# A change to a kernel

A Trainium2 kernel in Tile. Each change is traced through the code before it is run; then its result is given, and at the end why.

## The inputs

From the reference program:

~~~python
D_MODEL = 4096
BATCH = 1
SEQ = 256
DEPTH = 1
CHUNK = 64
W_A = 4096
H_A = 16
BW_A = W_A // H_A
CONV_W = 4
LRU_C = 8.0
W_B = 4096
G_B = 16
DG_B = W_B // G_B
SPATIAL = 128
MIX = W_A + W_B
IN_COLS = 2 * W_A + 3 * W_B
EPS = 1e-6
kernel_name = "hybrid_rglru_gmlp_parallel_heads"
_drawn_inputs = setup_inputs
def setup_inputs(seed: int = 0) -> dict:
    key = jax.random.key(seed)
    ks = jax.random.split(key, 16)
    f32 = jnp.float32
    x = jax.random.normal(ks[0], (BATCH, SEQ, D_MODEL), f32)
    norm_g = 1.0 + 0.1 * jax.random.normal(ks[1], (DEPTH, D_MODEL), f32)
    w_in = jax.random.normal(ks[2], (DEPTH, D_MODEL, IN_COLS), f32) * D_MODEL ** -0.5
    conv_w = jax.random.normal(ks[3], (DEPTH, CONV_W, W_A), f32) * CONV_W ** -0.5
    conv_b = 0.01 * jax.random.normal(ks[4], (DEPTH, W_A), f32)
    w_gate_a = jax.random.normal(ks[5], (DEPTH, H_A, BW_A, BW_A), f32) * BW_A ** -0.5
    b_gate_a = 0.01 * jax.random.normal(ks[6], (DEPTH, H_A, BW_A), f32)
    w_gate_x = jax.random.normal(ks[7], (DEPTH, H_A, BW_A, BW_A), f32) * BW_A ** -0.5
    b_gate_x = 0.01 * jax.random.normal(ks[8], (DEPTH, H_A, BW_A), f32)
    u0 = jax.random.uniform(ks[9], (DEPTH, W_A), f32, minval=0.9, maxval=0.999)
    a0 = u0 ** (1.0 / LRU_C)
    lru_lambda = jnp.log(a0) - jnp.log1p(-a0)
    ln_v_g = 1.0 + 0.1 * jax.random.normal(ks[10], (DEPTH, W_B), f32)
    ln_v_b = 0.01 * jax.random.normal(ks[11], (DEPTH, W_B), f32)
    w_spatial = 0.5 * jax.random.normal(ks[12], (DEPTH, G_B, SPATIAL, SPATIAL), f32) * SPATIAL ** -0.5
    b_spatial = 1.0 + 0.1 * jax.random.normal(ks[13], (DEPTH, G_B, SPATIAL), f32)
    w_out = jax.random.normal(ks[14], (DEPTH, MIX, D_MODEL), f32) * MIX ** -0.5
    final_g = 1.0 + 0.1 * jax.random.normal(ks[15], (D_MODEL,), f32)
    return {"x": x, "norm_g": norm_g, "w_in": w_in, "conv_w": conv_w, "conv_b": conv_b,
            "w_gate_a": w_gate_a, "b_gate_a": b_gate_a, "w_gate_x": w_gate_x, "b_gate_x": b_gate_x,
            "lru_lambda": lru_lambda, "ln_v_g": ln_v_g, "ln_v_b": ln_v_b,
            "w_spatial": w_spatial, "b_spatial": b_spatial, "w_out": w_out, "final_g": final_g}
def setup_inputs(seed=0):
    import zlib
    import numpy as np
    out = dict(_drawn_inputs(seed))
    spreads = {}
    factors = {'conv_b': 3.766, 'b_gate_a': 64.0, 'b_gate_x': 64.0, 'ln_v_g': 5.115, 'ln_v_b': 58.885}
    for name, (base, spread) in spreads.items():
        noise = np.random.default_rng([zlib.crc32(name.encode()), seed]).standard_normal(out[name].shape)
        drawn = base * np.exp(spread * noise) if base else spread * noise
        out[name] = __import__('jax').numpy.asarray(drawn.astype(out[name].dtype))
    for name, factor in factors.items():
        out[name] = (out[name] * factor).astype(out[name].dtype)
    return out
~~~

## The kernel

This version passes the check below. Lines that stand in the diff are not repeated here, as marked.

~~~python
from contextlib import ExitStack
import concourse.bass as bass
import concourse.tile as tile
from concourse import mybir
from concourse._compat import with_exitstack
F32 = mybir.dt.float32
F32R = mybir.dt.float32r
AF = mybir.ActivationFunctionType
ALU = mybir.AluOpType
PSUM = bass.MemoryType.PSUM
P = 128
# ... lines 12 to 37 stand in the diff
    acc = const.tile([P, 2, D], F32, name="acc")
    prm = const.tile([P, 9, KT], F32, name="prm")
    ones = const.tile([P, P], F32, name="ones")
# ... lines 41 to 64 stand in the diff
        nc.vector.tensor_tensor(y, dst, dst, op=ALU.mult)
        nc.vector.tensor_tensor(y, y, var, op=ALU.mult)
        nc.vector.tensor_scalar(y, y, -0.5, 1.5, op0=ALU.mult, op1=ALU.add)
        nc.vector.tensor_tensor(dst, dst, y, op=ALU.mult)
    bctx = ExitStack()
    bconst = bctx.enter_context(tc.tile_pool(name="bconst", bufs=1))
# ... lines 71 to 127 stand in the diff
                    cs = slice(c * P, (c + 1) * P)
                    nc.tensor.matmul(
# ... lines 130 to 166 stand in the diff
                    ms = slice(m * P, (m + 1) * P)
# ... lines 168 to 323 stand in the diff
    import concourse.bacc as bacc
    from concourse.bass_utils import run_bass_kernel_spmd
    def arr(a):
        return np.ascontiguousarray(a)
# ... lines 328 to 346 stand in the diff
    args = [nc.dram_tensor(f"in_{n}", a.shape, mybir.dt.from_np(a.dtype), kind="ExternalInput").ap() for n, a in ins.items()]
    args.append(nc.dram_tensor("out_0", (S, D), F32, kind="ExternalOutput").ap())
    with tile.TileContext(nc) as tc:
        hybrid_trunk(tc, *args)
    r = run_bass_kernel_spmd(nc, [{f"in_{n}": a for n, a in ins.items()}], core_ids=[0])
    return np.asarray(r.results[0]["out_0"]).reshape(1, S, D)
~~~

## The check

Each version is built for the chip and then run in the instruction-level simulator with its race detector on. The run must end, and the outputs must be finite and agree with the reference within bounds. A version can fail by a data race, a semaphore race, a deadlock, NaN or inf, wrong values, a read of memory that it has not written, or a refusal by the build. The simulator fills memory that was never written with NaN and refuses most reads of bytes that still belong to an earlier tile. Tile gives a tile its slot at its first write; tiles of one tag take their slots in the order in which the code first writes them, while other ready work may be reordered; a deadlock over slots is found when the kernel is built.

## Change 1, to the kernel above

~~~diff
--- before.py
+++ after.py
@@ -12,26 +12,23 @@
 D = 4096
 S = 256
 KT = D // P
-NU = 16
 EPS = 1e-6
-X_A, G_A, U_B, V_B, G_B = (i * 4096 for i in range(5))
+X_A, G_A, U_B, G_B = 0, 16, 32, 48
+AHEAD = 3
 N_G, C_W, C_B, B_A, B_X, LAM = 0, 1, 5, 6, 7, 8
 @with_exitstack
-def hybrid_trunk(ctx: ExitStack, tc: tile.TileContext, x, xt, par, w_in, w_ga, w_gx, ln_g, ln_b, ws_t, b_sp, w_out, f_g, out):
+def hybrid_trunk(ctx: ExitStack, tc: tile.TileContext, x, xt, par, w_p, w_v, w_g, ln_g, ln_b, ws_t, b_sp, w_o, f_g, out):
     nc = tc.nc
-    w_in_v = w_in.rearrange("(k p) e -> p k e", p=P)
-    w_out_v = w_out.rearrange("(k p) d -> p k d", p=P)
     xt_v = xt.rearrange("(k p) t -> p k t", p=P)
     x_v = x.rearrange("(m p) d -> p m d", p=P)
     out_v = out.rearrange("(m p) d -> p m d", p=P)
     const = ctx.enter_context(tc.tile_pool(name="const", bufs=1))
     wraw = ctx.enter_context(tc.tile_pool(name="wraw", bufs=4))
-    whi = ctx.enter_context(tc.tile_pool(name="whi", bufs=3))
-    wlo = ctx.enter_context(tc.tile_pool(name="wlo", bufs=3))
-    mixp = ctx.enter_context(tc.tile_pool(name="mixp", bufs=2))
+    whi = ctx.enter_context(tc.tile_pool(name="whi", bufs=AHEAD + 1))
+    wlo = ctx.enter_context(tc.tile_pool(name="wlo", bufs=AHEAD + 1))
+    mixp = ctx.enter_context(tc.tile_pool(name="mixp", bufs=1))
     pj = ctx.enter_context(tc.tile_pool(name="pj", bufs=2, space=PSUM))
-    po = ctx.enter_context(tc.tile_pool(name="po", bufs=2, space=PSUM))
-    pg = ctx.enter_context(tc.tile_pool(name="pg", bufs=2, space=PSUM))
+    po = ctx.enter_context(tc.tile_pool(name="po", bufs=4, space=PSUM))
     xctx = ExitStack()
     xpool = xctx.enter_context(tc.tile_pool(name="xpool", bufs=1, side="right"))
     xs = xpool.tile([P, KT, 2, S], F32R, name="xs")
@@ -41,24 +38,70 @@
     rstd_bc = const.tile([P, S], F32, name="rstd_bc")
     rstd_tok = const.tile([P, 2], F32, name="rstd_tok")
     sp4 = const.tile([P, KT], F32, name="sp4")
-    nc.sync.dma_start(prm, par)
-    nc.vector.memset(ones, 1.0)
+    nc.scalar.dma_start(prm, par[:, 0 : 9 * KT].rearrange("p (r k) -> p r k", r=9))
+    nc.gpsimd.memset(ones, 1.0)
     def prm_col(which, k):
         return prm[:, which, k : k + 1]
-    def split(hi, lo, src):
+    def split(hi, lo, src, sub=nc.vector):
         nc.scalar.copy(hi, src)
-        nc.vector.tensor_tensor(lo, src, hi.bitcast(F32), op=ALU.subtract)
-    def weights(src, kt, n):
-        raw = wraw.tile([P, kt, n], F32, tag="raw", name="raw")
-        nc.sync.dma_start(raw, src)
-        hi = whi.tile([P, kt, n], F32R, tag="hi", name="hi")
-        lo = wlo.tile([P, kt, n], F32R, tag="lo", name="lo")
-        split(hi, lo, raw)
+        sub.tensor_tensor(lo, src, hi.bitcast(F32), op=ALU.subtract)
+    plan = [("v", n, q) for n in range(8) for q in range(16)]
+    def plan_p(block):
+        return [("p", block, q) for q in range(8)]
+    def plan_o(e):
+        return [("o", 2 * e + q, n) for n in range(8) for q in range(2)]
+    for e in range(8):
+        plan += plan_p(U_B + 2 * e) + plan_p(U_B + 2 * e + 1) + plan_p(G_B + 2 * e) + plan_p(G_B + 2 * e + 1)
+        plan += plan_o(8 + e - 1) if e else []
+    for e in range(8):
+        plan += plan_p(X_A + 2 * e) + plan_p(X_A + 2 * e + 1) + plan_p(G_A + 2 * e) + plan_p(G_A + 2 * e + 1)
+        plan += [("g", 2 * e, 0), ("g", 2 * e + 1, 0)] + plan_o(e - 1 if e else 15)
+    plan += [("o", 14, n) for n in range(8)]
+    sources = {"v": w_v, "p": w_p, "g": w_g, "o": w_o}
+    ready, todo = [], []
+    issued = [0]
+    def load_split(key, hi_pool, lo_pool, hi_tag, sub=nc.vector, parts=1):
+        shape = [P, 4, S] if key[0] in "pg" else [P, 2, 512]
+        src = sources[key[0]]
+        src = src[key[1]] if key[0] == "g" else src[key[1], key[2]]
+        raw = wraw.tile(shape, F32, tag="raw", name="raw")
+        hi = hi_pool.tile(shape, F32R, tag=hi_tag + "hi", name="hi")
+        lo = lo_pool.tile(shape, F32R, tag=hi_tag + "lo", name="lo")
+        step = shape[1] // parts
+        for i in range(0, shape[1], step):
+            nc.sync.dma_start(raw[:, i : i + step, :], src[:, i : i + step, :])
+        for i in range(0, shape[1], step):
+            split(hi[:, i : i + step, :], lo[:, i : i + step, :], raw[:, i : i + step, :], sub)
         return hi, lo
-    def rsqrt_mean(dst, ssum, work, n, name):
+    def load_x(q, parts):
+        raw = wraw.tile([P, 4, S], F32, tag="raw", name="raw")
+        step = 4 // parts
+        for i in range(0, 4, step):
+            nc.sync.dma_start(raw[:, i : i + step, :], xt_v[:, 4 * q + i : 4 * q + i + step, :])
+        for j in range(4):
+            k = 4 * q + j
+            nc.scalar.activation(xs[:, k, 0, :], raw[:, j, :], AF.Copy, scale=prm_col(N_G, k))
+            nc.vector.scalar_tensor_tensor(
+                xs[:, k, 1, :], raw[:, j, :], prm_col(N_G, k), xs[:, k, 0, :].bitcast(F32), op0=ALU.mult, op1=ALU.subtract
+            )
+    def take(*key):
+        assert plan[issued[0] - len(ready)] == key, (plan[issued[0] - len(ready)], key)
+        while issued[0] < len(plan) and len(ready) <= AHEAD:
+            nxt = plan[issued[0]]
+            if nxt[:2] == ("v", 0) and nxt[2] % 2 == 0:
+                load_x(nxt[2] // 2, 2 if nxt[2] == 0 else 1)
+            ready.append(load_split(nxt, whi, wlo, "", parts=2 if nxt == ("v", 0, 0) else 1))
+            issued[0] += 1
+        return ready.pop(0)
+    def work(n=2):
+        for _ in range(min(n, len(todo))):
+            todo.pop(0)()
+    def flush():
+        work(len(todo))
+    def rsqrt_mean(dst, ssum, pool, n, name):
         w = list(dst.shape)
-        var = work.tile(w, F32, tag="rs_var", name=f"rs_var_{name}")
-        y = work.tile(w, F32, tag="rs_y", name=f"rs_y_{name}")
+        var = pool.tile(w, F32, tag="rs_var", name=f"rs_var_{name}")
+        y = pool.tile(w, F32, tag="rs_y", name=f"rs_y_{name}")
         nc.vector.tensor_scalar(var, ssum, 1.0 / n, EPS, op0=ALU.mult, op1=ALU.add)
         nc.scalar.activation(y, var, AF.Sqrt)
         nc.vector.reciprocal(dst, y)
@@ -71,57 +114,56 @@
     head = ExitStack()
     hp = head.enter_context(tc.tile_pool(name="hp", bufs=1))
     hp2 = head.enter_context(tc.tile_pool(name="hp2", bufs=2))
-    sqs = hp.tile([P, 4, S], F32, name="sqs")
-    for q in range(KT // 4):
-        raw = wraw.tile([P, 4, S], F32, tag="raw", name="raw")
-        nc.sync.dma_start(raw, xt_v[:, 4 * q : 4 * q + 4, :])
-        for j in range(4):
-            k = 4 * q + j
-            nc.scalar.activation(xs[:, k, 0, :], raw[:, j, :], AF.Copy, scale=prm_col(N_G, k))
-            nc.vector.scalar_tensor_tensor(
-                xs[:, k, 1, :], raw[:, j, :], prm_col(N_G, k), xs[:, k, 0, :].bitcast(F32), op0=ALU.mult, op1=ALU.subtract
-            )
-        if q == 0:
-            nc.scalar.square(sqs, raw)
-        else:
-            sq = hp2.tile([P, 4, S], F32, name="sq")
-            nc.scalar.square(sq, raw)
-            nc.gpsimd.tensor_tensor(sqs, sqs, sq, op=ALU.add)
-    def row_scale():
-        s2 = hp.tile([P, 2, S], F32, name="s2")
-        s1 = hp.tile([P, S], F32, name="s1")
-        nc.vector.tensor_tensor(s2, sqs[:, 0:2, :], sqs[:, 2:4, :], op=ALU.add)
-        nc.vector.tensor_tensor(s1, s2[:, 0, :], s2[:, 1, :], op=ALU.add)
-        pb = pg.tile([P, 512], F32, tag="pg", name="pb")
-        nc.tensor.matmul(pb[:, :S], lhsT=ones, rhs=s1, start=True, stop=True)
-        pt = pg.tile([P, 512], F32, tag="pg", name="pt")
-        for m in range(2):
-            nc.tensor.matmul(pt[:, m : m + 1], lhsT=s1[:, m * P : (m + 1) * P], rhs=ones[:, 0:1], start=True, stop=True)
-        rsqrt_mean(rstd_bc, pb[:, :S], hp, D, "bc")
-        rsqrt_mean(rstd_tok, pt[:, 0:2], hp2, D, "tok")
+    eye = hp.tile([P, P], F32, name="eye")
+    xsq = hp.tile([P, 2, 8], F32, name="xsq")
+    def queue_row_scale():
+        def square(m, n):
+            t = hp2.tile([P, 512], F32, tag="junk", name="junk")
+            nc.scalar.activation(t, acc[:, m, n * 512 : (n + 1) * 512], AF.Square, accum_out=xsq[:, m, n : n + 1])
+        def scale():
+            tot = hp.tile([P, 2], F32, name="tot")
+            nc.vector.tensor_reduce(tot, xsq, axis=mybir.AxisListType.X, op=ALU.add)
+            rsqrt_mean(rstd_tok, tot, hp2, D, "tok")
+            pb = po.tile([P, 512], F32, tag="po", name="pb")
+            for m in range(2):
+                diag = hp2.tile([P, P], F32, tag="diag", name="diag")
+                nc.vector.tensor_scalar(diag, eye, rstd_tok[:, m : m + 1], None, op0=ALU.mult)
+                nc.tensor.matmul(pb[:, m * P : (m + 1) * P], lhsT=ones, rhs=diag, start=True, stop=True)
+            nc.scalar.copy(rstd_bc, pb[:, 0:S])
+        for n in range(8):
+            for m in range(2):
+                todo.append(lambda m=m, n=n: square(m, n))
+        todo.append(scale)
+    def queue_softplus():
         lam = prm[:, LAM, :]
         s = hp.tile([P, KT], F32, name="sp_s")
         z = hp.tile([P, KT], F32, name="sp_z")
         z2 = hp.tile([P, KT], F32, name="sp_z2")
         pl = hp.tile([P, KT], F32, name="sp_pl")
-        nc.scalar.activation(s, lam, AF.Abs)
-        nc.scalar.activation(s, s, AF.Sigmoid, scale=-1.0)
-        nc.vector.tensor_scalar(z, s, -1.0, 2.0, op0=ALU.mult, op1=ALU.add)
-        nc.vector.reciprocal(z, z)
-        nc.vector.tensor_tensor(z, z, s, op=ALU.mult)
-        nc.vector.tensor_tensor(z2, z, z, op=ALU.mult)
-        nc.vector.tensor_scalar(pl, z2, 1.0 / 17, 1.0 / 15, op0=ALU.mult, op1=ALU.add)
-        for c in (13, 11, 9, 7, 5, 3, 1):
+        def first():
+            nc.scalar.activation(s, lam, AF.Abs)
+            nc.scalar.activation(s, s, AF.Sigmoid, scale=-1.0)
+            nc.vector.tensor_scalar(z, s, -1.0, 2.0, op0=ALU.mult, op1=ALU.add)
+            nc.vector.reciprocal(z, z)
+            nc.vector.tensor_tensor(z, z, s, op=ALU.mult)
+            nc.vector.tensor_tensor(z2, z, z, op=ALU.mult)
+            nc.vector.tensor_scalar(pl, z2, 1.0 / 17, 1.0 / 15, op0=ALU.mult, op1=ALU.add)
+        def term(c):
             nc.vector.tensor_tensor(pl, pl, z2, op=ALU.mult)
             nc.vector.tensor_scalar(pl, pl, 1.0 / c, None, op0=ALU.add)
-        nc.vector.tensor_tensor(pl, pl, z, op=ALU.mult)
-        nc.vector.tensor_scalar(z, lam, -1.0, 0.0, op0=ALU.mult, op1=ALU.max)
-        nc.vector.scalar_tensor_tensor(pl, pl, 2.0, z, op0=ALU.mult, op1=ALU.add)
-        nc.vector.tensor_scalar(sp4, pl, 4.0, None, op0=ALU.mult)
-    def project(col0):
+        def final():
+            nc.vector.tensor_tensor(pl, pl, z, op=ALU.mult)
+            nc.vector.tensor_scalar(z, lam, -1.0, 0.0, op0=ALU.mult, op1=ALU.max)
+            nc.vector.scalar_tensor_tensor(pl, pl, 2.0, z, op0=ALU.mult, op1=ALU.add)
+            nc.vector.tensor_scalar(sp4, pl, 4.0, None, op0=ALU.mult)
+        todo.append(first)
+        for c in (13, 11, 9, 7, 5, 3, 1):
+            todo.append(lambda c=c: term(c))
+        todo.append(final)
+    def project(block):
         ps = pj.tile([P, 2, 512], F32, tag="pj", name="ps")
         for q in range(KT // 4):
-            hi, lo = weights(w_in_v[:, 4 * q : 4 * q + 4, col0 : col0 + S], 4, S)
+            hi, lo = take("p", block, q)
             for c in range(2):
                 for j in range(4):
                     k = 4 * q + j
@@ -130,37 +172,54 @@
                         ps[:, c, :], lhsT=hi[:, j, cs], rhs=xs[:, k, :, :].rearrange("p h t -> p (h t)"), start=k == 0, stop=False
                     )
                     nc.tensor.matmul(ps[:, c, 0:S], lhsT=lo[:, j, cs], rhs=xs[:, k, 0, :], start=False, stop=k == KT - 1)
+            work()
         return ps
-    def collect(dst, ps, work):
-        t = work.tile([P, 2, S], F32, tag="ev", name="ev")
+    def collect(dst, ps, pool, tag):
+        t = pool.tile([P, 2, S], F32, tag=tag, name="ev")
         nc.scalar.copy(t, ps[:, :, S:])
         nc.vector.tensor_tensor(t, ps[:, :, 0:S], t, op=ALU.add)
         nc.gpsimd.tensor_tensor(dst, t, rstd_bc.unsqueeze(1).broadcast_to([P, 2, S]), op=ALU.mult)
-    def out_project(e, mix, last=False):
+    def out_step(ps, mix, k, chunk, j, m, start, stop):
+        hi, lo = chunk
+        ms = slice(m * P, (m + 1) * P)
+        nc.tensor.matmul(ps, lhsT=mix[:, k, 0, ms], rhs=hi[:, j, :], start=start, stop=False)
+        nc.tensor.matmul(ps, lhsT=mix[:, k, 0, ms], rhs=lo[:, j, :], start=False, stop=False)
+        nc.tensor.matmul(ps, lhsT=mix[:, k, 1, ms], rhs=hi[:, j, :], start=False, stop=stop)
+    def add_out(ps, m, n):
+        ns = slice(n * 512, (n + 1) * 512)
+        nc.vector.tensor_tensor(acc[:, m, ns], ps, acc[:, m, ns], op=ALU.add)
+    def out_project(e, mix, extra=None):
         for n in range(8):
-            ns = slice(n * 512, (n + 1) * 512)
-            w = [weights(w_out_v[:, 4 * e + 2 * q : 4 * e + 2 * q + 2, ns], 2, 512) for q in range(2)]
+            ps = [po.tile([P, 512], F32, tag="po", name="po_t") for _ in range(2)]
+            for q in range(2):
+                chunk = take("o", 2 * e + q, n)
+                for m in range(2):
+                    for j in range(2):
+                        out_step(ps[m], mix, 2 * q + j, chunk, j, m, q + j == 0, q + j == 2)
+                work()
             for m in range(2):
-                ms = slice(m * P, (m + 1) * P)
-                ps = po.tile([P, 512], F32, tag="po", name="po_t")
-                for k in range(4):
-                    hi, lo = w[k // 2]
-                    nc.tensor.matmul(ps, lhsT=mix[:, k, 0, ms], rhs=hi[:, k % 2, :], start=k == 0, stop=False)
-                    nc.tensor.matmul(ps, lhsT=mix[:, k, 0, ms], rhs=lo[:, k % 2, :], start=False, stop=False)
-                    nc.tensor.matmul(ps, lhsT=mix[:, k, 1, ms], rhs=hi[:, k % 2, :], start=False, stop=k == 3)
-                nc.vector.tensor_tensor(acc[:, m, ns], ps, acc[:, m, ns], op=ALU.add)
-                if last:
-                    sqt = fin.tile([P, 512], F32, tag="sqt", name="sqt")
-                    nc.scalar.activation(sqt, acc[:, m, ns], AF.Square, accum_out=ssq[:, m, n : n + 1])
+                add_out(ps[m], m, n)
+            if extra is not None:
+                extra(n)
     v = bconst.tile([P, 2, D], F32, name="v")
     stats = bconst.tile([P, 2, 8, 6], F32, name="stats")
     mv = bconst.tile([P, 2, 2], F32, name="mv")
     rv = bconst.tile([P, 2], F32, name="rv")
+    def queue_v(n, ps):
+        def one(m):
+            ns = slice(n * 512, (n + 1) * 512)
+            nc.scalar.activation(v[:, m, ns], ps[:, m, :], AF.Gelu, scale=rstd_tok[:, m : m + 1])
+            nc.vector.bn_stats(stats[:, m, n, :], v[:, m, ns])
+        todo.append(lambda: one(0))
+        todo.append(lambda: one(1))
+    def v_stats():
+        for m in range(2):
+            nc.vector.bn_aggr(mv[:, m, :], stats[:, m, :, :])
+        rsqrt_mean(rv, mv[:, :, 1], bconst, 1.0, "ln")
     for n in range(8):
-        ns = slice(n * 512, (n + 1) * 512)
         ps = pj.tile([P, 2, 512], F32, tag="pj", name="ps")
         for q in range(KT // 2):
-            hi, lo = weights(w_in_v[:, 2 * q : 2 * q + 2, V_B + n * 512 : V_B + (n + 1) * 512], 2, 512)
+            hi, lo = take("v", n, q)
             for j in range(2):
                 k = 2 * q + j
                 for m in range(2):
@@ -168,156 +227,232 @@
                     nc.tensor.matmul(ps[:, m, :], lhsT=xs[:, k, 0, ms], rhs=hi[:, j, :], start=k == 0, stop=False)
                     nc.tensor.matmul(ps[:, m, :], lhsT=xs[:, k, 0, ms], rhs=lo[:, j, :], start=False, stop=False)
                     nc.tensor.matmul(ps[:, m, :], lhsT=xs[:, k, 1, ms], rhs=hi[:, j, :], start=False, stop=k == KT - 1)
+            if n == 0 and q >= 12:
+                i = q - 12
+                nc.sync.dma_start(acc[:, :, i * 1024 : (i + 1) * 1024], x_v[:, :, i * 1024 : (i + 1) * 1024])
+            if n > 0:
+                work()
         if n == 0:
-            row_scale()
-        for m in range(2):
-            nc.scalar.activation(v[:, m, ns], ps[:, m, :], AF.Gelu, scale=rstd_tok[:, m : m + 1])
-            nc.vector.bn_stats(stats[:, m, n, :], v[:, m, ns])
-        if n == 4:
-            nc.sync.dma_start(acc, x_v)
-    for m in range(2):
-        nc.vector.bn_aggr(mv[:, m, :], stats[:, m, :, :])
-    rsqrt_mean(rv, mv[:, :, 1], hp2, 1.0, "ln")
+            nc.sync.dma_start(eye, par[:, 9 * KT :])
+            queue_row_scale()
+        queue_v(n, ps)
+        if n == 1:
+            queue_softplus()
+    todo.append(v_stats)
+    flush()
     head.close()
     b1 = bctx.enter_context(tc.tile_pool(name="b1", bufs=1))
     b2 = bctx.enter_context(tc.tile_pool(name="b2", bufs=2))
     pending = None
-    for e in range(8):
-        cs = slice(e * 512, (e + 1) * 512)
-        gain = b1.tile([P, 512], F32, name="gain")
-        nc.sync.dma_start(gain, ln_g[:, cs].partition_broadcast(P))
-        shift = b1.tile([P, 512], F32, name="shift")
-        nc.sync.dma_start(shift, ln_b[:, cs].partition_broadcast(P))
-        ws = b1.tile([P, 2, P], F32, name="ws")
+    def load_spatial(e):
+        ws = b2.tile([P, 2, P], F32, name="ws")
         nc.sync.dma_start(ws, ws_t[2 * e : 2 * e + 2].rearrange("g j i -> j g i"))
-        bs = b1.tile([P, 2, P], F32, name="bs")
+        bs = b2.tile([P, 2, P], F32, name="bs")
         nc.sync.dma_start(bs, b_sp[:, 2 * e * P : (2 * e + 2) * P].rearrange("o (g i) -> o g i", g=2).partition_broadcast(P))
         nc.gpsimd.memset(ws[64:128, :, 0:64], 0.0)
+        return ws, bs
+    def normalise(h):
+        cs = slice(h * S, (h + 1) * S)
+        gain = b1.tile([P, S], F32, name="gain")
+        nc.sync.dma_start(gain, ln_g[:, cs].partition_broadcast(P))
+        shift = b1.tile([P, S], F32, name="shift")
+        nc.sync.dma_start(shift, ln_b[:, cs].partition_broadcast(P))
         for m in range(2):
             nc.vector.tensor_scalar(
                 v[:, m, cs], v[:, m, cs], mv[:, m, 0:1], rv[:, m : m + 1], op0=ALU.subtract, op1=ALU.mult
             )
             nc.gpsimd.tensor_tensor(v[:, m, cs], v[:, m, cs], gain, op=ALU.mult)
             nc.gpsimd.tensor_tensor(v[:, m, cs], v[:, m, cs], shift, op=ALU.add)
-        mix = mixp.tile([P, 4, 2, S], F32R, tag="mix", name="mix")
-        u, gb = [], []
-        for i in range(2):
-            t = b2.tile([P, 2, S], F32, name="u")
-            collect(t, project(U_B + (2 * e + i) * S), b1)
-            nc.scalar.activation(t, t, AF.Gelu)
-            u.append(t)
-        for i in range(2):
-            t = b2.tile([P, 2, S], F32, name="gb")
-            collect(t, project(G_B + (2 * e + i) * S), b1)
-            sg = b1.tile([P, 2, S], F32, name="sg")
+    def queue_u(t, ps):
+        todo.append(lambda: collect(t, ps, b2, "tmp"))
+        todo.append(lambda: nc.scalar.activation(t, t, AF.Gelu))
+    def queue_silu(t, ps, pool, tag):
+        def silu():
+            sg = pool.tile([P, 2, S], F32, tag=tag, name="sg")
             nc.scalar.activation(sg, t, AF.Sigmoid)
             nc.gpsimd.tensor_tensor(t, t, sg, op=ALU.mult)
-            gb.append(t)
-        for i in range(2):
-            pm = pg.tile([P, 2, 2, P], F32, tag="pg", name="pm")
+        todo.append(lambda: collect(t, ps, pool, tag))
+        todo.append(silu)
+    def queue_mix(i, mix, pm, bs, u, gb):
+        s = []
+        def one():
+            s.append(b2.tile([P, 4, P], F32, tag="tmp", name="s"))
+            nc.vector.tensor_tensor(
+                s[0], pm.rearrange("p d n t -> p (d n) t"), bs[:, i, :].unsqueeze(1).broadcast_to([P, 4, P]), op=ALU.add
+            )
+            sv = s[0].rearrange("p (d n) t -> p d (n t)", d=2)
+            nc.gpsimd.tensor_tensor(sv, u, sv, op=ALU.mult)
+            nc.gpsimd.tensor_tensor(sv, sv, gb, op=ALU.mult)
+        def two():
+            sv = s[0].rearrange("p (d n) t -> p d (n t)", d=2)
+            split(mix[:, 2 * i : 2 * i + 2, 0, :], mix[:, 2 * i : 2 * i + 2, 1, :], sv)
+        todo.append(one)
+        todo.append(two)
+    for e in range(8):
+        ws, bs = load_spatial(e)
+        todo.append(lambda e=e: normalise(2 * e))
+        todo.append(lambda e=e: normalise(2 * e + 1))
+        u = [b2.tile([P, 2, S], F32, name="u") for _ in range(2)]
+        for i in range(2):
+            queue_u(u[i], project(U_B + 2 * e + i))
+        gb = [b2.tile([P, 2, S], F32, name="gb") for _ in range(2)]
+        for i in range(2):
+            queue_silu(gb[i], project(G_B + 2 * e + i), b2, "tmp")
+        pms = []
+        for i in range(2):
+            pm = po.tile([P, 2, 2, P], F32, tag="po", name="pm")
             for d in range(2):
                 c0 = (2 * e + i) * S + d * P
                 for n in range(2):
                     nc.tensor.matmul(pm[:, d, n, :], lhsT=v[:, n, c0 : c0 + P], rhs=ws[:, i, :], start=True, stop=True)
-            s = b1.tile([P, 4, P], F32, name="s")
-            nc.vector.tensor_tensor(
-                s, pm.rearrange("p d n t -> p (d n) t"), bs[:, i, :].unsqueeze(1).broadcast_to([P, 4, P]), op=ALU.add
-            )
-            sv = s.rearrange("p (d n) t -> p d (n t)", d=2)
-            nc.gpsimd.tensor_tensor(sv, u[i], sv, op=ALU.mult)
-            nc.gpsimd.tensor_tensor(sv, sv, gb[i], op=ALU.mult)
-            split(mix[:, 2 * i : 2 * i + 2, 0, :], mix[:, 2 * i : 2 * i + 2, 1, :], sv)
+            pms.append(pm)
         if pending is not None:
             out_project(*pending)
-        pending = (16 // 2 + e, mix)
+            flush()
+        mix = mixp.tile([P, 4, 2, S], F32R, tag="mix", name="mix")
+        for i in range(2):
+            queue_mix(i, mix, pms[i], bs, u[i], gb[i])
+        pending = (8 + e, mix)
+    flush()
     bctx.close()
+    mixa = ctx.enter_context(tc.tile_pool(name="mixa", bufs=1))
     a1 = ctx.enter_context(tc.tile_pool(name="a1", bufs=1))
     a2 = ctx.enter_context(tc.tile_pool(name="a2", bufs=2))
     ssq = a1.tile([P, 2, 8], F32, name="ssq")
+    def queue_conv(h, ps, y, yh, yl):
+        xp = a2.tile([P, 2, S + 3], F32, name="xp")
+        def conv(c):
+            k = 2 * h + c
+            nc.vector.tensor_scalar(
+                y[:, c, :], xp[:, c, 0:S], prm_col(C_W, k), prm_col(C_B, k), op0=ALU.mult, op1=ALU.add
+            )
+            for tap in range(1, 4):
+                nc.vector.scalar_tensor_tensor(
+                    y[:, c, :], xp[:, c, tap : tap + S], prm_col(C_W + tap, k), y[:, c, :], op0=ALU.mult, op1=ALU.add
+                )
+        def one():
+            nc.gpsimd.memset(xp[:, :, 0:3], 0.0)
+            collect(xp[:, :, 3:], ps, a2, "tmp")
+        todo.append(one)
+        todo.append(lambda: conv(0))
+        todo.append(lambda: conv(1))
+        todo.append(lambda: split(yh, yl, y))
+    def gate_products(h, yh, yl):
+        gh, gl = take("g", h, 0)
+        both = []
+        for w in range(2):
+            ps = po.tile([P, 2, S], F32, tag="po", name="pgate")
+            for c in range(2):
+                cs = slice(c * P, (c + 1) * P)
+                for k in range(2):
+                    nc.tensor.matmul(ps[:, c, :], lhsT=gh[:, 2 * w + k, cs], rhs=yh[:, k, :], start=k == 0, stop=False)
+                    nc.tensor.matmul(ps[:, c, :], lhsT=gh[:, 2 * w + k, cs], rhs=yl[:, k, :], start=False, stop=False)
+                    nc.tensor.matmul(ps[:, c, :], lhsT=gl[:, 2 * w + k, cs], rhs=yh[:, k, :], start=False, stop=k == 1)
+            both.append(ps)
+        return both
+    def gate_values(h, both):
+        gate = []
+        for ps, bias, nm in zip(both, (B_A, B_X), "ri"):
+            o = a2.tile([P, 2, S], F32, name=f"gate_{nm}")
+            for c in range(2):
+                nc.scalar.activation(o[:, c, :], ps[:, c, :], AF.Sigmoid, bias=prm_col(bias, 2 * h + c))
+            gate.append(o)
+        for c in range(2):
+            nc.scalar.activation(gate[0][:, c, :], gate[0][:, c, :], AF.Tanh, scale=sp4[:, 2 * h + c : 2 * h + c + 1])
+        return gate
+    def queue_scan(i, y, r, gi, g, mix):
+        rec = a2.tile([P, 2, S], F32, name="rec")
+        sq2 = a2.tile([P, 2, S], F32, name="sq2")
+        def one(c):
+            nc.vector.tensor_scalar(rec[:, c, :], r[:, c, :], 1.0, None, op0=ALU.add)
+            nc.vector.reciprocal(rec[:, c, :], rec[:, c, :])
+        def two():
+            nc.gpsimd.tensor_tensor(gi, gi, y, op=ALU.mult)
+            nc.gpsimd.tensor_tensor(gi, gi, rec, op=ALU.mult)
+            nc.vector.tensor_scalar(r, r, -1.0, 1.0, op0=ALU.mult, op1=ALU.add)
+        def three():
+            nc.gpsimd.tensor_tensor(gi, gi, sq2, op=ALU.mult)
+            nc.vector.tensor_tensor(r, r, rec, op=ALU.mult)
+        def four():
+            for c in range(2):
+                nc.vector.tensor_tensor_scan(sq2[:, c, :], r[:, c, :], gi[:, c, :], 0.0, op0=ALU.mult, op1=ALU.add)
+        def five():
+            nc.gpsimd.tensor_tensor(g, g, sq2, op=ALU.mult)
+        def six():
+            split(mix[:, 2 * i : 2 * i + 2, 0, :], mix[:, 2 * i : 2 * i + 2, 1, :], g)
+        return sq2, [lambda: one(0), lambda: one(1), two, three, four, five, six]
+    res = []
+    def resident(n):
+        res.append(load_split(("o", 15, n), resp, resp, f"r{n}", sub=nc.gpsimd))
     for e in range(8):
-        mix = mixp.tile([P, 4, 2, S], F32R, tag="mix", name="mix")
-        ys, yhs, yls, gs = [], [], [], []
-        for i in range(2):
-            h = 2 * e + i
-            xp = a1.tile([P, 2, S + 3], F32, name="xp")
-            nc.gpsimd.memset(xp[:, :, 0:3], 0.0)
-            collect(xp[:, :, 3:], project(X_A + h * S), a1)
+        ys = []
+        for i in range(2):
             y = a2.tile([P, 2, S], F32, name="y")
-            for c in range(2):
-                k = 2 * h + c
-                nc.vector.tensor_scalar(
-                    y[:, c, :], xp[:, c, 0:S], prm_col(C_W, k), prm_col(C_B, k), op0=ALU.mult, op1=ALU.add
-                )
-                for tap in range(1, 4):
-                    nc.vector.scalar_tensor_tensor(
-                        y[:, c, :], xp[:, c, tap : tap + S], prm_col(C_W + tap, k), y[:, c, :], op0=ALU.mult, op1=ALU.add
-                    )
             yh = a2.tile([P, 2, S], F32R, name="yh")
             yl = a2.tile([P, 2, S], F32R, name="yl")
-            split(yh, yl, y)
-            ys.append(y), yhs.append(yh), yls.append(yl)
-        for i in range(2):
-            t = a2.tile([P, 2, S], F32, name="ga")
-            collect(t, project(G_A + (2 * e + i) * S), a1)
-            gs.append(t)
-        for i in range(2):
-            h = 2 * e + i
-            y, yh, yl, g = ys[i], yhs[i], yls[i], gs[i]
-            gate = []
-            for w, bias, nm in ((w_ga, B_A, "r"), (w_gx, B_X, "i")):
-                gr = a1.tile([P, 2, S], F32, name="gw")
-                nc.sync.dma_start(gr, w[h].rearrange("(k p) j -> p k j", p=P))
-                gh = a1.tile([P, 2, S], F32R, name="gwh")
-                gl = a1.tile([P, 2, S], F32R, name="gwl")
-                split(gh, gl, gr)
-                ps = pg.tile([P, 2, S], F32, tag="pg", name="pgate")
-                for c in range(2):
-                    cs = slice(c * P, (c + 1) * P)
-                    for k in range(2):
-                        nc.tensor.matmul(ps[:, c, :], lhsT=gh[:, k, cs], rhs=yh[:, k, :], start=k == 0, stop=False)
-                        nc.tensor.matmul(ps[:, c, :], lhsT=gh[:, k, cs], rhs=yl[:, k, :], start=False, stop=False)
-                        nc.tensor.matmul(ps[:, c, :], lhsT=gl[:, k, cs], rhs=yh[:, k, :], start=False, stop=k == 1)
-                o = a1.tile([P, 2, S], F32, name=f"gate_{nm}")
-                for c in range(2):
-                    nc.scalar.activation(o[:, c, :], ps[:, c, :], AF.Sigmoid, bias=prm_col(bias, 2 * h + c))
-                gate.append(o)
-            r, gi = gate
-            sg = a1.tile([P, 2, S], F32, name="sga")
-            nc.scalar.activation(sg, g, AF.Sigmoid)
-            nc.gpsimd.tensor_tensor(g, g, sg, op=ALU.mult)
-            for c in range(2):
-                nc.scalar.activation(r[:, c, :], r[:, c, :], AF.Tanh, scale=sp4[:, 2 * h + c : 2 * h + c + 1])
-            rec = a1.tile([P, 2, S], F32, name="rec")
-            nc.vector.tensor_scalar(rec, r, 1.0, None, op0=ALU.add)
-            nc.vector.reciprocal(rec, rec)
-            sq2 = a1.tile([P, 2, S], F32, name="sq2")
-            nc.scalar.activation(sq2, r, AF.Sqrt, scale=4.0)
-            nc.vector.tensor_scalar(r, r, -1.0, 1.0, op0=ALU.mult, op1=ALU.add)
-            nc.vector.tensor_tensor(r, r, rec, op=ALU.mult)
-            nc.gpsimd.tensor_tensor(gi, gi, y, op=ALU.mult)
-            nc.gpsimd.tensor_tensor(gi, gi, rec, op=ALU.mult)
-            nc.gpsimd.tensor_tensor(gi, gi, sq2, op=ALU.mult)
-            for c in range(2):
-                nc.vector.tensor_tensor_scan(sq2[:, c, :], r[:, c, :], gi[:, c, :], 0.0, op0=ALU.mult, op1=ALU.add)
-            nc.vector.tensor_tensor(g, g, sq2, op=ALU.mult)
-            split(mix[:, 2 * i : 2 * i + 2, 0, :], mix[:, 2 * i : 2 * i + 2, 1, :], g)
-        out_project(*pending)
+            queue_conv(2 * e + i, project(X_A + 2 * e + i), y, yh, yl)
+            ys.append((y, yh, yl))
+        gs = []
+        for i in range(2):
+            g = a2.tile([P, 2, S], F32, name="ga")
+            queue_silu(g, project(G_A + 2 * e + i), a2, "tmp")
+            gs.append(g)
+        flush()
+        both = [gate_products(2 * e + i, *ys[i][1:]) for i in range(2)]
+        mix = (mixp if e % 2 else mixa).tile([P, 4, 2, S], F32R, tag="mix", name="mix")
+        gates = [gate_values(2 * e + i, both[i]) for i in range(2)]
+        steps = []
+        for i in range(2):
+            sq2, st = queue_scan(i, ys[i][0], *gates[i], gs[i], mix)
+            nc.scalar.activation(sq2, gates[i][0], AF.Sqrt, scale=4.0)
+            steps.append(st)
+        for pair in zip(*steps):
+            todo.extend(pair)
+        if e == 7:
+            xctx.close()
+            resp = ctx.enter_context(tc.tile_pool(name="resp", bufs=1, side="right"))
+            fin = ctx.enter_context(tc.tile_pool(name="fin", bufs=2))
+            fin1 = ctx.enter_context(tc.tile_pool(name="fin1", bufs=1))
+            fg = fin1.tile([P, D], F32, name="fg")
+            nc.sync.dma_start(fg, f_g.partition_broadcast(P))
+        out_project(*pending, extra=None if e < 7 else lambda n: resident(n - 4) if n >= 4 else None)
+        flush()
         pending = (e, mix)
-    xctx.close()
-    fin = ctx.enter_context(tc.tile_pool(name="fin", bufs=2, side="right"))
-    fin1 = ctx.enter_context(tc.tile_pool(name="fin1", bufs=1, side="right"))
-    fg = fin1.tile([P, D], F32, name="fg")
-    nc.sync.dma_start(fg, f_g.partition_broadcast(P))
-    out_project(*pending, last=True)
+    for n in range(8):
+        ps = [po.tile([P, 512], F32, tag="po", name="po_t") for _ in range(2)]
+        chunk = take("o", 14, n)
+        for m in range(2):
+            for j in range(2):
+                out_step(ps[m], mix, j, chunk, j, m, j == 0, j == 1)
+        for m in range(2):
+            add_out(ps[m], m, n)
+        if n % 2 == 0:
+            resident(4 + n // 2)
     for m in range(2):
+        for n in range(8):
+            ns = slice(n * 512, (n + 1) * 512)
+            ps = po.tile([P, 512], F32, tag="po", name="po_t")
+            for j in range(2):
+                out_step(ps, mix, 2 + j, res[n], j, m, j == 0, j == 1)
+            add_out(ps, m, n)
+            t = fin.tile([P, 512], F32, tag="sqt", name="sqt")
+            nc.scalar.activation(t, acc[:, m, ns], AF.Square, accum_out=ssq[:, m, n : n + 1])
+            (nc.vector if n == 7 else nc.gpsimd).tensor_tensor(acc[:, m, ns], acc[:, m, ns], fg[:, ns], op=ALU.mult)
+            work()
         tot = a2.tile([P, 1], F32, name="tot")
         rs = a2.tile([P, 1], F32, name="rs")
         nc.vector.tensor_reduce(tot, ssq[:, m, :], axis=mybir.AxisListType.X, op=ALU.add)
         rsqrt_mean(rs, tot, a2, D, f"out{m}")
+        def finish(m, n, rs, vector):
+            ns = slice(n * 512, (n + 1) * 512)
+            if vector:
+                nc.vector.tensor_scalar(acc[:, m, ns], acc[:, m, ns], rs, None, op0=ALU.mult)
+            else:
+                nc.scalar.mul(acc[:, m, ns], acc[:, m, ns], rs)
+            nc.sync.dma_start(out_v[:, m, ns], acc[:, m, ns])
         for n in range(8):
-            ns = slice(n * 512, (n + 1) * 512)
-            nc.vector.scalar_tensor_tensor(acc[:, m, ns], acc[:, m, ns], rs, fg[:, ns], op0=ALU.mult, op1=ALU.mult)
-            nc.sync.dma_start(out_v[:, m, ns], acc[:, m, ns])
+            todo.append(lambda m=m, n=n, rs=rs: finish(m, n, rs, m and n % 2))
+    flush()
 def kernel(x, norm_g, w_in, conv_w, conv_b, w_gate_a, b_gate_a, w_gate_x, b_gate_x, lru_lambda, ln_v_g, ln_v_b,
            w_spatial, b_spatial, w_out, final_g):
     import numpy as np
@@ -328,19 +463,24 @@
     x2 = np.asarray(x).reshape(S, D)
     rows = [np.asarray(norm_g).reshape(1, D), np.asarray(conv_w).reshape(4, D), np.asarray(conv_b).reshape(1, D),
             np.asarray(b_gate_a).reshape(1, D), np.asarray(b_gate_x).reshape(1, D), np.asarray(lru_lambda).reshape(1, D)]
-    par = np.concatenate(rows, 0).reshape(9, KT, P).transpose(2, 0, 1)
+    par = np.concatenate(rows, 0).reshape(9, KT, P).transpose(2, 0, 1).reshape(P, 9 * KT)
+    par = np.concatenate([par, np.eye(P, dtype=par.dtype)], 1)
+    w = np.asarray(w_in)[0]
+    blocks = w.reshape(8, 4, P, 80, S).transpose(3, 0, 2, 1, 4)
+    slabs = w[:, 12288:16384].reshape(16, 2, P, 8, 512).transpose(3, 0, 2, 1, 4)
+    gates = np.stack([np.asarray(w_gate_a)[0], np.asarray(w_gate_x)[0]], 1).reshape(16, 2, 2, P, S)
     ins = {
         "x": arr(x2),
         "xt": arr(x2.T),
         "par": arr(par),
-        "w_in": arr(np.asarray(w_in)[0]),
-        "w_ga": arr(np.asarray(w_gate_a)[0]),
-        "w_gx": arr(np.asarray(w_gate_x)[0]),
+        "w_p": np.concatenate([blocks[:48], blocks[64:]], 0),
+        "w_v": arr(slabs),
+        "w_g": arr(gates.transpose(0, 3, 1, 2, 4).reshape(16, P, 4, S)),
         "ln_g": arr(ln_v_g),
         "ln_b": arr(ln_v_b),
         "ws_t": arr(np.asarray(w_spatial)[0].transpose(0, 2, 1)),
         "b_sp": arr(np.asarray(b_spatial).reshape(1, -1)),
-        "w_out": arr(np.asarray(w_out)[0]),
+        "w_out": arr(np.asarray(w_out)[0].reshape(32, 2, P, 8, 512).transpose(0, 3, 2, 1, 4)),
         "f_g": arr(np.asarray(final_g).reshape(1, D)),
     }
     nc = bacc.Bacc("TRN2", target_bir_lowering=False, num_devices=1)
~~~

### Trace

1. Hunks in order.
- Constants: `AHEAD = 3`, block bases in units of 256 columns.
- Pools: `whi`/`wlo` at 4 bufs, `mixp` at 1, `po` at 4, `pg` gone.
- `prm` and `ones` move to other engines. A prefetch list (`plan`, `take`, `ready`) and a queue of closures (`todo`, `work`, `flush`) appear.
- Row scale is taken from `acc` through `eye`/`diag`; softplus is queued.
- `project`, `out_project` and the v loop use `take`.
- The B heads move tiles to `b2` (bufs 2). The A heads move nearly everything to `a2` (bufs 2) and add `mixa`.
- Tail: `resp` on the right, `fin` and `fin1` on the left, `res` chunks. Host packing changes.

2. Does `take` follow `plan`? The v loop asks for `("v", n, q)` with n below 8 and q below 16, matching the list. B asks for U, U, G, G, then for e > 0 the chunks of 8+e-1. A asks for X, X, G, G, two `g`, then o of 15 at e=0 and of e-1 afterwards. The tail asks for `("o", 14, n)`, which is chunk e=7, q=0. `("o", 15, n)` is loaded outside the list by `resident`. `issued[0] - len(ready)` is the next index, so the asserts hold.

3. Do the prefetch slots suffice? At the first `take`, `len(ready) <= 3` admits four entries, then one is popped. The next call adds a fifth pair, which reuses the slot of entry 0. Entry 0's matmuls were traced before that call, so the release depends on earlier work only. `load_x` takes a `raw` slot in the same order and reads it at once. No cycle arises.

4. PSUM: `pj` is [P, 2, 512] fp32, two banks, times 2 bufs: 4 banks. `po` is 4 tiles of at most 2048 bytes: 4 banks. The sum is 8. In B, `pms` holds two `po` slots through `out_project`, whose pairs turn over in the other two, since slots come from a free pool. The readers of `pm` come in the next head's first `work()` calls, before the next `pm` is written.

5. Is `rstd_tok` written before Gelu reads it? `acc` arrives by four DMAs at n=0, q=12 to 15. `queue_row_scale` then adds 16 squares and `scale`, and `queue_v(0)` two more. At n=1, 16 trips times 2 closures exceed the 19 queued, in FIFO order. The squares fill all of `xsq` before the reduce. `rstd_bc` comes from `ones` times `diag`, which puts each token's rstd on all partitions. `eye` is sent by its DMA before `scale` is traced. `sp4` is final by `flush()`.

6. Mix tiles: in B, `mixp` has one slot. `out_project(*pending)` and `flush()` precede the next `mix`, whose writes are queued later, so the old reader comes first. In A, e=0 uses `mixa` while the pending tile is in `mixp`; parity alternates after that. At e=7 the tile is in `mixp` and the pending one in `mixa`. The `u` and `gb` closures of head e+1 queue behind `queue_mix` of head e, so old reads are traced first. This closes.

7. SBUF in phase B, bytes per partition, padded to 32.
- const: 32768 + 1152 + 512 + 1024 + 32 + 128 = 35616.
- wraw, whi, wlo: 3 × 16384 = 49152. mixp: 8192. xs: 65536. Running sum 158496.
- bconst: 32768 + 384 + 32 + 32 + 64 = 33280, giving 191776.
- b1: 2048. b2: (1024 + 1024 + 2048 + 2048 + 2048) × 2 = 16384. Total 210208.

The Trainium skill's SBUF page gives 224 KiB active less a 16 KiB descriptor scratch, about 208 KiB or 212992. Phase B fits with 2784 bytes left. The earlier version's B phase sums to about 212192, also under that figure.

8. SBUF in phase A before the tail. `bconst`, `b1` and `b2` are gone.
- 158496 + mixa 8192 = 166688. a1: `ssq` 64.
- a2 tags: `xp` 2 × 259 × 4 = 2072, padded 2080. Nine tags of 2048: tmp, y, yh, yl, ga, gate_r, gate_i, rec, sq2, together 18432. tot, rs, rs_var, rs_y: 128. One set is 20640, two are 41280.
- Total 208032, with 4960 bytes left.

9. SBUF at e=7: what does `xctx.close()` give back, and what is asked for? It returns 65536. Then `resp` is opened with tags `r0hi`, `r0lo` to `r7hi`, `r7lo`. `resident` runs for 0 to 3 in `out_project` (n = 4 to 7) and for 4 to 7 in the tail (n = 0, 2, 4, 6). Each tile is [P, 2, 512] F32R, 4096 bytes. Sixteen tags at bufs=1 are 65536, exactly the room of `xs`.

So `fin` and `fin1` must fit in the 4960 left over. `fg` is [P, 4096] F32, 16384 bytes. `sqt` is 2048 × 2 = 4096. Together they are 20480.

10. Could another pool have closed by then? `wraw`, `whi`, `wlo`, `mixp`, `mixa`, `a1` and `a2` are all entered on `ctx`, which ends with the function. Only `xctx`, `head` and `bctx` are closed by hand. The tail needs 142496 + 65536 + 20480 = 228512 bytes, 15520 above 212992. It would fit only in the full 229376 of active memory, with no descriptor scratch reserved. In the earlier version `fin` and `fin1` stood on the right in the room `xs` had left; here `resp` takes that room.

11. Could the tags of `resp` share? `hi_tag + "hi"` with `f"r{n}"` differs for each n, and `res[n]` is read for both m in the last loops, so all sixteen stay live together. `fg` is live from e=7 to the last multiply. The pools are distinct and overlap in time.

12. Remaining operands: GpSimd is given memsets (`ones` among them), `tensor_tensor` on SBUF tiles (`acc`, `fg`, `raw`, `hi` among them) and no PSUM operand; `add_out` is on VectorE. `accum_out` goes to SBUF. Host packing: w_in blocks 0 to 47 and 64 to 79 match `G_B = 48`, and columns 12288 to 16384 are V. `w_out` as 32 chunks of 256 rows matches `2 * e + q`.

13. Weighing. Ordering, PSUM slots, plan keys and values close. The one open count is space once `resp`, `fin` and `fin1` join the pools of phase A: 228512 bytes against about 212992 usable. That is met on every schedule, when the build places the pools. The forecast is a refusal for lack of SBUF space; the residual doubt is whether the scratch is really withheld from a kernel that issues no DMA from GpSimd.

Verdict before the run: the build refuses it (chance of passing: 34 in 100).

### Result

The version was refused by the build.

~~~text
ValueError: Not enough space for pool "fin1" with 16 kb per partition, max_allocated=0 in MemoryType.SB. There was 0.6875 kb per partition left
  Pool allocated at kernel.py:415
  line 490, in kernel: hybrid_trunk(tc, *args)
~~~

## Trying a fix

Steps 9 and 10 found this: `fin1` asks 16 kb, all of it `fg`; 0.6875 kb is what remained once `resp` and `fin` were placed. Four `raw` slots of 4096 bytes make exactly 16 kb and fall idle after the last `resident` call.

~~~diff
--- before.py
+++ after.py
@@ -413,7 +413,4 @@
             resp = ctx.enter_context(tc.tile_pool(name="resp", bufs=1, side="right"))
             fin = ctx.enter_context(tc.tile_pool(name="fin", bufs=2))
-            fin1 = ctx.enter_context(tc.tile_pool(name="fin1", bufs=1))
-            fg = fin1.tile([P, D], F32, name="fg")
-            nc.sync.dma_start(fg, f_g.partition_broadcast(P))
         out_project(*pending, extra=None if e < 7 else lambda n: resident(n - 4) if n >= 4 else None)
         flush()
@@ -429,4 +426,9 @@
         if n % 2 == 0:
             resident(4 + n // 2)
+    fg = []
+    for i in range(4):
+        piece = wraw.tile([P, 1024], F32, tag="raw", name="raw")
+        nc.sync.dma_start(piece, f_g[:, i * 1024 : (i + 1) * 1024].partition_broadcast(P))
+        fg.append(piece)
     for m in range(2):
         for n in range(8):
@@ -438,5 +440,6 @@
             t = fin.tile([P, 512], F32, tag="sqt", name="sqt")
             nc.scalar.activation(t, acc[:, m, ns], AF.Square, accum_out=ssq[:, m, n : n + 1])
-            (nc.vector if n == 7 else nc.gpsimd).tensor_tensor(acc[:, m, ns], acc[:, m, ns], fg[:, ns], op=ALU.mult)
+            fs = slice(n % 2 * 512, (n % 2 + 1) * 512)
+            (nc.vector if n == 7 else nc.gpsimd).tensor_tensor(acc[:, m, ns], acc[:, m, ns], fg[n // 2][:, fs], op=ALU.mult)
             work()
         tot = a2.tile([P, 1], F32, name="tot")
~~~

No pool grows and `fin1` disappears, so the 16 kb request is gone. The four pieces are the last tiles of tag `raw`; each slot frees once its last split has run, and no later tile needs one, so holding all four to the end closes no cycle. Space now fits by 0.6875 kb. What remains is a fault in the rest of the change that the refusal hid. Chance of passing: 83 in 100.

The patched version passed the check.

The pass confirms that `fg` fits in the four `raw` slots and that the check finds no second fault behind the refusal; the patched version was not run on a chip. It removes the fault and moves a load: that of `fg`, written at e = 7 in change 1, now waits for those slots. The four `hi` slots have the same bytes, but the last of them is in use until the last `("o", 14, n)` product.

## Why change 1 failed

Pools that are open at one time must fit together in the partition; the message reports a breach of this rule, and the build applies it before any schedule counts. `xctx.close()` is the one close at e = 7, and `resp` spends it. In the first kernel `fin` and `fin1`, 20480 bytes, stood on the right in the room of `xs`, and there was no `resp`.

On a chip. The build refuses this version, so no program exists and nothing reaches a chip.

The trace in hindsight. The forecast was right. Steps 9 and 10 decided it.

One number misses. Steps 8 and 9 give 4960 bytes left; the message leaves 704 after `fin`, so 4800 before it. Step 10's "15520 above 212992" is right as a sum, but the build was 15680 bytes short. The printed tiles do sum to 208032 with each padded to 32 bytes. What takes the other 160 bytes, whether a usable size slightly under the skill page's rounded 208 KiB or further padding, is not printed. Step 7's "2784 bytes left" is taken from the same 212992 and is equally uncertain; the pass shows that phase B fits.

The result settles step 13's doubt: about 16 KiB is withheld although no DMA is issued from GpSimd. The remaining sums, 210208, 212192 and 228512, recount correctly.

To carry over. When a change opens or enlarges a pool, list which pools are open at the same time and add up their bytes. Room freed by a closed pool counts once: what one open pool takes of it, another open pool cannot.
